# A change to a kernel

A Trainium2 kernel in Tile for eight cores. Each change is traced through the code before it is run; then its result is given, and at the end why.

## The inputs

From the reference program:

~~~python
D_MODEL = 2048
BATCH = 1
SEQ = 1024
DEPTH = 1
N_META = 16
MIX_WIDTH = D_MODEL
CONV_HEADS = 8
CONV_CH = MIX_WIDTH // 2
CONV_K = 31
POOL_WINDOWS = (2, 4, 8, 16)
POOL_GROUPS = len(POOL_WINDOWS)
POOL_CH = MIX_WIDTH - CONV_CH
POOL_GROUP_CH = POOL_CH // POOL_GROUPS
IN_COLS = 2 * CONV_CH + POOL_CH
N_EXPERT_GROUPS = 4
EXPERTS_PER_GROUP = 8
N_EXPERTS = N_EXPERT_GROUPS * EXPERTS_PER_GROUP
TOP_K = 2
EXPERT_HIDDEN = D_MODEL // 4
EXPERT_BLOCK = 128
DEEPNORM_ALPHA = (2.0 * DEPTH) ** 0.25
DEEPNORM_BETA = (8.0 * DEPTH) ** -0.25
LN_EPS = 1e-5
kernel_name = "hymba_conformer_pool_hmoe_deepnorm"
_first_inputs = setup_float32
_narrow_inputs = setup_float32
~~~

The reference program's inputs, by name, type and shape, before any split over the cores:

~~~text
x: bfloat16 [1, 1024, 2048]
meta_tokens: bfloat16 [16, 2048]
ln_in_g: bfloat16 [2048]
ln_in_b: bfloat16 [2048]
w_in: bfloat16 [1, 2048, 3072]
b_in: bfloat16 [1, 3072]
conv_w: bfloat16 [1, 31, 1, 1024]
conv_b: bfloat16 [1, 1024]
conv_ln_g: bfloat16 [1, 1024]
conv_ln_b: bfloat16 [1, 1024]
pool_w: bfloat16 [1, 4, 256, 256]
pool_b: bfloat16 [1, 4, 256]
pool_scale: bfloat16 [1, 1024]
w_out: bfloat16 [1, 2048, 2048]
b_out: bfloat16 [1, 2048]
ln_mix_g: bfloat16 [1, 2048]
ln_mix_b: bfloat16 [1, 2048]
router_group_w: bfloat16 [1, 2048, 4]
router_group_b: bfloat16 [1, 4]
router_expert_w: bfloat16 [1, 2048, 32]
router_expert_b: bfloat16 [1, 32]
w_gate: bfloat16 [1, 32, 2048, 512]
w_up: bfloat16 [1, 32, 2048, 512]
w_down: bfloat16 [1, 32, 512, 2048]
ln_ffn_g: bfloat16 [1, 2048]
ln_ffn_b: bfloat16 [1, 2048]
~~~

## The kernel

This version passes the check below. Parts that the changes do not touch are left out, as marked.

~~~python
import concourse.bass as bass
import concourse.tile as tile
from concourse import mybir
BF = mybir.dt.bfloat16
F32 = mybir.dt.float32
I32 = mybir.dt.int32
U32 = mybir.dt.uint32
ACT = mybir.ActivationFunctionType
ALU = mybir.AluOpType
GROUPS = [list(range(8))]
ALPHA = 2.0 ** 0.25
EPS = 1e-5
HALO = 30
NT = 512 + HALO
ND = 14
def input_shard_spec():
    cg = ("core_b", "hbm")
    return {
        "conv_w": (None, None, None, cg),
        "conv_b": (None, cg),
        "pool_w": (None, cg, None, None),
        "pool_b": (None, cg, None),
        "pool_scale": (None, cg),
    }
def bcast(ap, axis, n):
    v = ap.unsqueeze(axis)
    shape = list(v.shape)
    shape[axis] = n
    return v.to_broadcast(shape)
def kernel(tc, ins, outs):
    nc = tc.nc
    out = outs[0]
    pid = nc.partition_id()
    half = pid // 4
    cg = pid % 4
    dram = tc.tile_pool(name="dram", bufs=1, space=bass.MemoryType.DRAM)
    arena_p = tc.tile_pool(name="arena", bufs=1)
    keep_p = tc.tile_pool(name="keep", bufs=1)
    with dram as dr, arena_p as arena, keep_p as keep:
        K = 1024
        def at(shape, dt, name, off):
            return arena.tile(shape, dt, name=name, offset=off)
        hall = [dr.tile([1024, 1024], BF, name=f"hall{i}") for i in range(2)]
        ET = mybir.EngineType
        def after(inst, first, sync=True):
            cls = mybir.DependencyClass.Sync if sync else mybir.DependencyClass.NoSync
            tc.add_manual_dep(inst.ins, first.ins.name, mybir.DependencyInfo(cls, mybir.DependencyReason.DATA), reason="kernel order")
        xt = [at([128, 2048], BF, f"x{i}", 64 * K + 4 * K * i) for i in range(4)]
        hx = at([32, 2, 2048], BF, "hx", 132 * K)
        nc.vector.memset(hx[:, 0, :], 0.0)
        nc.scalar.dma_start(out=hx[14:30, 0, :], in_=ins["meta_tokens"][:, :])
        nc.scalar.dma_start(out=hx[0:30, 1, :], in_=ins["x"][0, 482:512, :])
        for i in range(4):
            nc.sync.dma_start(out=xt[i][:], in_=ins["x"][0, bass.ds(half * 512 + i * 128, 128), :])
        w_in = at([128, 3, 16, 256], BF, "w_in", 80 * K)
        def load_w_in():
            for j in (1, 0, 2):
                for q in range(2):
                    nc.sync.dma_start(
                        out=w_in[:, j, q * 8:(q + 1) * 8, :],
                        in_=ins["w_in"][0, q * 1024:(q + 1) * 1024, bass.ds(cg * 256 + j * 1024, 256)].rearrange("(k p) c -> p k c", p=128),
                    )
        S = {}
        def slot(i):
            S[i] = at([128, 8192], BF, f"slot{i}", 16 * i * K)
        def load(nm, e, i, dep=None):
            k = 4 if nm == "w_down" else 16
            v = S[i][:].rearrange("p (k f) -> p k f", k=k)
            hk = k // 2
            src = ins[nm][0, bass.ds(pid + 8 * e, 1)].rearrange("o (k p) f -> p (o k) f", p=128)
            for z in range(2):
                dma = nc.sync.dma_start(out=v[:, z * hk:(z + 1) * hk, :], in_=src[:, z * hk:(z + 1) * hk, :])
                if dep is not None:
                    after(dma, dep)
            return v
        def load_half(nm, e, i, z, dep):
            v = S[i][:].rearrange("p (k f) -> p k f", k=16)
            src = ins[nm][0, bass.ds(pid + 8 * e, 1)].rearrange("o (k p) f -> p (o k) f", p=128)
            dma = nc.sync.dma_start(out=v[:, z * 8:(z + 1) * 8, :], in_=src[:, z * 8:(z + 1) * 8, :])
            if dep is not None:
                after(dma, dep)
            return v
        wg, wu, wd = [None] * 4, [None] * 4, [None] * 4
        ident = keep.tile([128, 128], BF, name="ident")
        nc.gpsimd.memset(ident[:], 1.0)
        nc.gpsimd.affine_select(out=ident[:], in_=ident[:], pattern=[[1, 128]], compare_op=ALU.is_equal, fill=0.0, base=0, channel_multiplier=-1)
        identf = keep.tile([128, 128], F32, name="identf")
        nc.vector.tensor_copy(identf[:], ident[:])
        ones = keep.tile([128, 128], BF, name="ones")
        nc.vector.memset(ones[:], 1.0)
        upper = keep.tile([128, 128], BF, name="upper")
        nc.gpsimd.affine_select(out=upper[:], in_=ones[:], pattern=[[1, 128]], compare_op=ALU.is_gt, fill=0.0, base=0, channel_multiplier=-1)
        mhalf = keep.tile([128, 1], F32, name="mhalf")
        nc.vector.memset(mhalf[:], -0.5)
        it256 = keep.tile([128, 256], BF, name="it256")
        nc.gpsimd.iota(it256[:], pattern=[[1, 256]], base=0, channel_multiplier=0, allow_small_or_imprecise_dtypes=True)
        itx = keep.tile([128, 32], F32, name="itx")
        nc.gpsimd.iota(itx[:].rearrange("p (a b) -> p a b", a=8), pattern=[[1, 8], [8, 4]], base=0, channel_multiplier=0, allow_small_or_imprecise_dtypes=True)
        iR = keep.tile([128, 8], F32, name="iR")
        nc.gpsimd.iota(iR[:], pattern=[[1, 8]], base=0, channel_multiplier=0, allow_small_or_imprecise_dtypes=True)
        iP = keep.tile([128, 1], F32, name="iP")
        nc.gpsimd.iota(iP[:], pattern=[[0, 1]], base=0, channel_multiplier=1, allow_small_or_imprecise_dtypes=True)
        tab = keep.tile([128, 8], F32, name="tab")
        for g in range(4):
            nc.vector.memset(tab[:, g:g + 1], 1.0 / (2 << g))
            nc.vector.memset(tab[:, g + 4:g + 5], 1.0 / (2 << g))
        tab2 = keep.tile([128, 8], F32, name="tab2")
        nc.vector.memset(tab2[:, 0:4], 0.0)
        nc.vector.memset(tab2[:, 4:8], 1.0)
        invw = keep.tile([128, 1], F32, name="invw")
        nc.vector.tensor_copy(invw[:], tab[:, bass.ds(pid, 1)])
        mpad = keep.tile([128, 1], F32, name="mpad")
        nc.vector.tensor_copy(mpad[:], tab2[:, bass.ds(pid, 1)])
        h1 = keep.tile([128, 2048], BF, name="h1")
        own = keep.tile([128, 8], F32, name="own")
        pows = []
        def rstd_of(pool, var, n, tag):
            r = pool.tile([128, 1], F32, name="rstd" + tag)
            t = pool.tile([128, 1], F32, name="vare" + tag)
            nc.vector.tensor_scalar(out=t[:n], in0=var, scalar1=EPS, scalar2=None, op0=ALU.add)
            pows.append(nc.gpsimd.tensor_tensor(out=r[:n], in0=t[:n], in1=mhalf[:n, 0:1], op=ALU.pow))
            return r
        def ln_stats(pool, src, n, tag):
            st = pool.tile([128, 4, 6], F32, name="st" + tag)
            for c in range(4):
                nc.vector.bn_stats(out=st[:n, c, :], in_=src[:n, c * 512:(c + 1) * 512])
            mv = pool.tile([128, 2], F32, name="mv" + tag)
            nc.vector.bn_aggr(out=mv[:n], in_=st[:n])
            return mv, rstd_of(pool, mv[:n, 1:2], n, tag)
        def ln_stats_act(pool, src, junk, tag):
            s12 = pool.tile([128, 2], F32, name="s12" + tag)
            nc.scalar.activation(junk, src[:], ACT.Identity, accum_out=s12[:, 0:1])
            nc.scalar.activation(junk, src[:], ACT.Square, accum_out=s12[:, 1:2])
            mv = pool.tile([128, 2], F32, name="mv" + tag)
            nc.vector.tensor_scalar(out=mv[:], in0=s12[:], scalar1=1.0 / 2048, scalar2=None, op0=ALU.mult)
            m2 = pool.tile([128, 1], F32, name="m2" + tag)
            nc.vector.tensor_mul(m2[:], mv[:, 0:1], mv[:, 0:1])
            nc.vector.tensor_tensor(out=mv[:, 1:2], in0=mv[:, 1:2], in1=m2[:], op=ALU.subtract)
            nc.vector.tensor_scalar(out=mv[:, 1:2], in0=mv[:, 1:2], scalar1=0.0, scalar2=None, op0=ALU.max)
            return mv, rstd_of(pool, mv[:, 1:2], 128, tag)
        with tc.tile_pool(name="pa", bufs=1) as pa:
            rows = pa.tile([64, 128], BF, name="rows")
            nc.vector.memset(rows[:], 0.0)
            r0 = 0
            vec = {}
            def addrows(name, ap, n):
                nonlocal r0
                nc.sync.dma_start(out=rows[r0:r0 + n, :], in_=ap.rearrange("(n p) -> n p", p=128))
                vec[name] = r0
                r0 += n
            addrows("lig", ins["ln_in_g"][:], 16)
            addrows("lib", ins["ln_in_b"][:], 16)
            for j, nm in enumerate(("ba", "bg", "bu")):
                nc.sync.dma_start(out=rows[r0:r0 + 2, :], in_=ins["b_in"][0, bass.ds(cg * 256 + j * 1024, 256)].rearrange("(n p) -> n p", p=128))
                vec[nm] = r0
                r0 += 2
# ... lines 157 to 161 left out
            cw = pa.tile([32, 256], BF, name="cw")
            nc.sync.dma_start(out=cw[0:31, :], in_=ins["conv_w"][0, :, 0, :])
            pw = pa.tile([128, 2, 256], BF, name="pw")
            nc.sync.dma_start(out=pw[:], in_=ins["pool_w"][0, 0].rearrange("(k p) e -> p k e", p=128))
            load_w_in()
            rw = pa.tile([128, 16, 36], BF, name="rw")
            with nc.allow_non_contiguous_dma("router weights"):
                nc.sync.dma_start(out=rw[:, :, 0:4], in_=ins["router_group_w"][0].rearrange("(k p) g -> p k g", p=128))
            nc.sync.dma_start(out=rw[:, :, 4:36], in_=ins["router_expert_w"][0].rearrange("(k p) g -> p k g", p=128))
            rb = pa.tile([128, 36], BF, name="rb")
            nc.sync.dma_start(out=rb[:, 0:4], in_=ins["router_group_b"][0:1, :].to_broadcast([128, 4]))
            nc.sync.dma_start(out=rb[:, 4:36], in_=ins["router_expert_b"][0:1, :].to_broadcast([128, 32]))
            vr = keep.tile([8, 2048], BF, name="vr")
            for i, ap in enumerate((ins["ln_in_g"][:].unsqueeze(0), ins["ln_in_b"][:].unsqueeze(0), ins["b_out"][0:1, :], ins["ln_mix_g"][0:1, :],
                                    ins["ln_mix_b"][0:1, :], ins["ln_ffn_g"][0:1, :], ins["ln_ffn_b"][0:1, :])):
                nc.sync.dma_start(out=vr[i:i + 1, :], in_=ap)
            nc.sync.dma_start(out=vr[7:8, :], in_=ins["ln_ffn_b"][0:1, :])
            xo = at([128, 2048], BF, "xo", 148 * K)
            nc.sync.dma_start(out=xo[0:64, :], in_=ins["x"][0, bass.ds(pid * 64, 64), :])
            nc.sync.dma_start(out=xo[64:128, :], in_=ins["x"][0, bass.ds(pid * 64 + 512, 64), :])
            for i in range(4):
                slot(i)
            lgi = at([128, 2048], BF, "lgi", 132 * K)
            nc.sync.dma_start(out=lgi[:], in_=ins["ln_in_g"][:].unsqueeze(0).to_broadcast([128, 2048]))
            wg[0] = load("w_gate", 0, 0)
            wu[0] = load("w_up", 0, 1)
            cols = keep.tile([128, 64], F32, name="cols")
            cwT = pa.tile([128, 2, 32], BF, name="cwT")
            cwTf = pa.tile([128, 2, 32], F32, name="cwTf")
            psA = tc.tile_pool(name="psA", bufs=2, space=bass.MemoryType.PSUM)
            with psA as ps:
                hsel = at([32, 2048], BF, "hsel", 140 * K)
                junk = at([128, 2048], BF, "junk", 144 * K)
                nc.scalar.copy(hsel[:30].unsqueeze(1), hx[:30, bass.ds(half, 1), :])
                srcs = [(xt[0], 128, 0), (hsel, 30, 0), (xt[1], 128, 0), (xt[2], 128, 1), (xt[3], 128, 1)]
# ... lines 197 to 202 left out
                tp0 = ps.tile([128, 64], BF, name="tp0", tag="tp")
                nc.tensor.transpose(tp0[:], rows[:], ident[:64, :64])
                nc.vector.tensor_copy(cols[:], tp0[:])
                for ct in range(2):
                    tp1 = ps.tile([128, 32], BF, name="tp1", tag="tp")
# ... lines 208 to 210 left out
                warm = ps.tile([128, 512], F32, name="warm", tag="c")
                for i in range(24):
                    nc.tensor.matmul(warm[:], lhsT=ident[:], rhs=xt[0][:, 0:512], start=True, stop=True)
                def col(name, i=0):
                    return cols[:, vec[name] + i:vec[name] + i + 1]
                pbs = pa.tile([128, 2], F32, name="pbs")
                nc.vector.tensor_mul(pbs[:], cols[:, vec["pb"]:vec["pb"] + 2], cols[:, vec["ps"]:vec["ps"] + 2])
                hT = at([128, 16, NT], BF, "hT", 104 * K)
                NA = 286
                NH = NT // 2
                def turn_in(kts, late):
                    for kt in kts:
                        tp = ps.tile([128, NA], BF, name="tpx", tag="tp")
                        ks = slice(kt * 128, (kt + 1) * 128)
                        if late:
                            cut, base = slice(NA, NT), 0
                        else:
                            cut, base = slice(0, NA), 30
                            nc.tensor.transpose(tp[:, 0:30], hsel[:30, ks], ident[:30, :30])
                        for i in range(2):
                            nc.tensor.transpose(tp[:, base + i * 128:base + 128 + i * 128], xt[2 * late + i][:, ks], ident[:])
                        n = cut.stop - cut.start
                        if kt % 2 == 0:
                            nc.scalar.activation(hT[:, kt, cut], tp[:, :n], ACT.Identity, bias=col("lib", kt), scale=col("lig", kt))
                        else:
                            nc.vector.tensor_scalar(out=hT[:, kt, cut], in0=tp[:, :n], scalar1=col("lig", kt), scalar2=col("lib", kt), op0=ALU.mult, op1=ALU.add)
                def proj_half(p, j, ct, s):
                    for kt in range(16):
                        nc.tensor.matmul(p[:, s, :NH], lhsT=w_in[:, j, kt, ct * 128:(ct + 1) * 128],
                                         rhs=hT[:, kt, s * NH:(s + 1) * NH], start=(kt == 0), stop=(kt == 15))
                def proj(j, ct):
                    p = ps.tile([128, 2, 512], F32, name="pj", tag="big")
                    for s in range(2):
                        proj_half(p, j, ct, s)
                    return p
                turn_in(range(16), 0)
                pg0 = ps.tile([128, 2, 512], F32, name="pj", tag="big")
                proj_half(pg0, 1, 0, 0)
                turn_in(range(16), 1)
                proj_half(pg0, 1, 0, 1)
                diag = at([128, 2, 31 - ND, 128], BF, "diag", 121 * K)
                for ct in range(2):
                    dg = nc.gpsimd.tensor_tensor(
# ... lines 254 to 257 left out
                sel = pa.tile([8, 9, 128], BF, name="sel")
                self_ = keep.tile([8, 2, 128], BF, name="self_")
# ... lines 260 to 265 left out
                nc.vector.tensor_add(sel[:, 7, :], sel[:, 7, :], sel[:, 2, :])
                res = at([128, 2048], F32, "res", 152 * K)
                def residual():
                    mvo, rso = ln_stats_act(pa, xo, junk[:], "o")
                    ro = pa.tile([128, 2], F32, name="ro")
                    nc.vector.tensor_scalar(out=ro[:, 0:1], in0=rso[:], scalar1=ALPHA, scalar2=None, op0=ALU.mult)
                    nc.vector.scalar_tensor_tensor(out=ro[:, 1:2], in0=mvo[:, 0:1], scalar=-1.0, in1=ro[:, 0:1], op0=ALU.mult, op1=ALU.mult)
                    nc.scalar.activation(res[:], xo[:], ACT.Identity, bias=ro[:, 1:2], scale=ro[:, 0:1])
                    nc.gpsimd.tensor_tensor(out=res[:], in0=res[:], in1=lgi[:], op=ALU.mult)
                wo = [None] * 4
                def load_wo(q, off, dep=None, zs=(0, 1)):
                    if 0 in zs:
                        wo[q] = at([128, 4, 2048], BF, f"wo{q}", off * K)
                    for z in zs:
                        dma = nc.sync.dma_start(out=wo[q][:, 2 * z:2 * z + 2, :], in_=ins["w_out"][0, q * 512 + z * 256:q * 512 + (z + 1) * 256, :].rearrange("(k p) c -> p k c", p=128))
                        if dep is not None:
                            after(dma, dep)
                load_wo(2, 64)
                wg[1] = load("w_gate", 1, 2)
                send = pa.tile([128, 8, 4, 64], BF, name="send")
                d = pa.tile([128, 2, 512], BF, name="d")
                onesf = pa.tile([128, NT], BF, name="onesf")
# ... lines 288 to 290 left out
                for ct in range(2):
                    pg = proj(1, ct) if ct else pg0
                    sig = pa.tile([128, 2, NH], BF, name="sig")
                    nc.scalar.activation(sig[:], pg[:, :, :NH], ACT.Sigmoid, bias=col("bg", ct))
                    pv = proj(0, ct)
                    v = pa.tile([128, NT], BF, name=f"v{ct}")
                    nc.vector.scalar_tensor_tensor(out=v[:].rearrange("p (a b) -> p a b", a=2), in0=pv[:, :, :NH], scalar=col("ba", ct), in1=sig[:], op0=ALU.add, op1=ALU.mult)
                    nc.vector.tensor_scalar(out=v[:, 0:14], in0=v[:, 0:14], scalar1=mpad[:], scalar2=None, op0=ALU.mult)
                    acc = pa.tile([128, 512], F32, name=f"acc{ct}", tag=f"t2{ct}")
# ... lines 300 to 306 left out
                for ct in range(2):
                    pu = proj(2, ct)
                    u = pa.tile([128, NT], F32, name="u")
                    nc.scalar.activation(u[:].rearrange("p (a b) -> p a b", a=2), pu[:, :, :NH], ACT.Identity, bias=col("bu", ct))
                    cs = pa.tile([128, NT + 1], F32, name="cs")
                    nc.vector.memset(cs[:, 0:1], 0.0)
                    nc.vector.tensor_tensor_scan(out=cs[:, 1:NT + 1], data0=onesf[:], data1=u[:], initial=0.0, op0=ALU.mult, op1=ALU.add)
                    win = pa.tile([128, 512], F32, name="win", tag="t2a")
                    nc.gpsimd.tensor_tensor(out=win[:], in0=cs[:, 31:543], in1=cs[:, bass.ds(31 - wwin, 512)], op=ALU.subtract)
                    nc.vector.scalar_tensor_tensor(out=d[:, ct, :], in0=win[:], scalar=invw[:], in1=u[:, 30:], op0=ALU.mult, op1=ALU.subtract)
                dm = pa.tile([1, 8], F32, name="dm")
                nc.scalar.activation(dm[:, 0:1], u[0:1, 0:1], ACT.Sqrt, scale=0.0)
                for ct in range(2):
                    pc = ps.tile([128, 512], F32, name="pc", tag="c")
# ... lines 321 to 323 left out
                for et in range(2):
                    pp = ps.tile([128, 512], F32, name="pp", tag="c")
                    for ct in range(2):
                        nc.tensor.matmul(pp[:], lhsT=pw[:, ct, et * 128:(et + 1) * 128], rhs=d[:, ct, :], start=(ct == 0), stop=(ct == 1))
                    nc.scalar.activation(send[:, :, 2 + et, :], pp[:].rearrange("p (s t) -> p s t", s=8), ACT.Identity, bias=pbs[:, et:et + 1], scale=col("ps", et))
            load_wo(3, 80)
            load_wo(0, 96, zs=(0,))
            recv = pa.tile([128, 8, 4, 64], BF, name="recv")
            with tc.collective(replica_groups=GROUPS, shared_outs=[recv[:]], sems=1) as cc:
                (s0,) = cc.sems
                inc = cc.remote_dma_broadcast_einops(recv[:], send[:], remote_sem=s0, rearrange="R p S c t -> S p R c t")
                cc.wait_inc(s0, inc, acquire=[recv[:]])
            psB = tc.tile_pool(name="psB", bufs=1, space=bass.MemoryType.PSUM, reuse_waits="tile")
            with psB as ps:
                mixg = at([128, 2048], BF, "mixg", 144 * K)
                mixb = at([128, 2048], BF, "mixb", 148 * K)
                pm = [ps.tile([128, 512], F32, name=f"pm{n}") for n in range(4)]
                for n in range(4):
                    sl = slice(n * 512, (n + 1) * 512)
                    for i, dst in ((3, mixg), (4, mixb)):
                        pb_ = ps.tile([128, 512], F32, name="pbv", tag="s", bufs=2)
                        nc.tensor.matmul(pb_[:], lhsT=sel[:, i, :], rhs=vr[:, sl], start=True, stop=True)
                        nc.scalar.copy(dst[:, sl], pb_[:])
                    nc.tensor.matmul(pm[n][:], lhsT=sel[:, 7, :], rhs=vr[:, sl], start=True, stop=False)
                    nc.tensor.matmul(pm[n][:], lhsT=sel[:, 8, :], rhs=vr[:, sl], start=False, stop=False)
                sq = pa.tile([128, 8, 128], BF, name="sq", tag="t21")
                rv = recv[:].rearrange("p r c t -> p r (c t)")
                nc.vector.tensor_mul(sq[:], rv[:, :, 0:128], rv[:, :, 0:128])
                yp = pa.tile([128, 4, 2, 2, 64], BF, name="yp", tag="t2a")
# ... lines 353 to 358 left out
                pst = ps.tile([128, 2, 128], F32, name="pst", tag="s", bufs=2)
# ... lines 360 to 363 left out
                mu = pa.tile([128, 128], F32, name="mu")
                nc.vector.tensor_scalar(out=mu[:], in0=pst[:, 0, :], scalar1=1.0 / 1024, scalar2=None, op0=ALU.mult)
                musq = pa.tile([128, 128], F32, name="musq", tag="m128")
                nc.vector.tensor_mul(musq[:], mu[:], mu[:])
                var = pa.tile([128, 128], F32, name="var")
                nc.vector.scalar_tensor_tensor(out=var[:], in0=pst[:, 1, :], scalar=1.0 / 1024, in1=musq[:], op0=ALU.mult, op1=ALU.subtract)
                nc.vector.tensor_scalar(out=var[:], in0=var[:], scalar1=0.0, scalar2=EPS, op0=ALU.max, op1=ALU.add)
                rsd = pa.tile([128, 128], F32, name="rsd", tag="m128")
                nc.scalar.activation(var[:], var[:], ACT.Sqrt)
                nc.scalar.activation(dm[:, 3:4], var[0:1, 0:1], ACT.Silu, scale=0.0)
                nc.vector.reciprocal(rsd[:], var[:])
                z = at([128, 2, 4, 2, 64], F32, "z", 128 * K)
                for h in range(2):
                    m_b = bcast(bcast(mu[:, h * 64:(h + 1) * 64], 1, 2), 1, 4)
# ... lines 378 to 381 left out
                yc = pa.tile([128, 8, 2, 64], BF, name="yc", tag="t20")
                for kt in range(8):
                    nc.scalar.activation(yc[:, kt], z[:, :, kt // 2, kt % 2, :], ACT.Silu, bias=col("clb", kt), scale=col("clg", kt))
                nc.scalar.activation(dm[:, 1:2], yc[0:1, 7, 0, 0:1], ACT.Exp, scale=0.0)
                for kt in range(8, 16):
                    for n in range(4):
# ... lines 388 to 394 left out
                st = pa.tile([128, 4, 6], F32, name="stm")
                for n in range(4):
                    sl = slice(n * 512, (n + 1) * 512)
                    for kt in range(4, 8):
                        nc.tensor.matmul(pm[n][:], lhsT=yc[:, kt], rhs=wo[1][:, kt % 4, sl], start=False, stop=(kt == 7))
                    nc.vector.tensor_tensor(out=res[:, sl], in0=pm[n][:], in1=res[:, sl], op=ALU.add)
                    nc.vector.bn_stats(out=st[:, n, :], in_=res[:, sl])
                mvm = pa.tile([128, 2], F32, name="mvm")
                nc.vector.bn_aggr(out=mvm[:], in_=st[:])
                rsm = rstd_of(pa, mvm[:, 1:2], 128, "m")
                nmm = pa.tile([128, 1], F32, name="nmm")
                nc.vector.scalar_tensor_tensor(out=nmm[:], in0=mvm[:, 0:1], scalar=-1.0, in1=rsm[:], op0=ALU.mult, op1=ALU.mult)
                nc.scalar.activation(res[:, 1536:2048], res[:, 1536:2048], ACT.Identity, bias=nmm[:], scale=rsm[:])
                h1T = at([128, 16, 128], BF, "h1T", 136 * K)
                def ag_send(cc, sem, q):
                    hv = hall[q][:, :]
                    return cc.remote_dma_broadcast_einops(hv, h1[:, q * 1024:(q + 1) * 1024], remote_sem=sem, repeat="R p f -> S (R p) f")
                hvs = [hall[q][:, :] for q in range(2)]
                for q in range(2):
                    for c in range(2):
                        sl = slice(q * 1024 + c * 512, q * 1024 + (c + 1) * 512)
                        if q == 1 and c == 1:
                            nc.gpsimd.tensor_mul(res[:, sl], res[:, sl], mixg[:, sl])
                            nc.gpsimd.tensor_add(h1[:, sl], res[:, sl], mixb[:, sl])
                            continue
                        nc.vector.scalar_tensor_tensor(out=res[:, sl], in0=res[:, sl], scalar=mvm[:, 0:1], in1=mixg[:, sl], op0=ALU.subtract, op1=ALU.mult)
                        nc.vector.scalar_tensor_tensor(out=h1[:, sl], in0=res[:, sl], scalar=rsm[:], in1=mixb[:, sl], op0=ALU.mult, op1=ALU.add)
                    if q == 0:
                        with tc.collective(replica_groups=GROUPS, shared_outs=[hvs[0]], sems=1) as cc:
                            inc = ag_send(cc, cc.sems[0], 0)
                            cc.wait_inc(cc.sems[0], inc, acquire=[hvs[0]])
                    tq = ps.tile([128, 8, 128], BF, name="tq", bufs=2)
                    for k in range(8):
# ... lines 428 to 430 left out
                plg = ps.tile([128, 36], F32, name="plg", tag="s", bufs=2)
                for kt in range(16):
                    nc.tensor.matmul(plg[:], lhsT=h1T[:, kt, :], rhs=rw[:, kt, :], start=(kt == 0), stop=(kt == 15))
                lg = pa.tile([128, 40], F32, name="lg")
# ... lines 435 to 438 left out
                gm = pa.tile([128, 8], F32, name="gm")
                gi = pa.tile([128, 8], U32, name="gi")
                nc.vector.max(out=gm[:], in_=lg[:, 0:8])
                nc.vector.max_index(out=gi[:], in_max=gm[:], in_values=lg[:, 0:8])
                gif = pa.tile([128, 1], F32, name="gif")
                nc.vector.tensor_copy(gif[:], gi[:, 0:1])
                pen = pa.tile([128, 4], F32, name="pen")
                nc.vector.tensor_scalar(out=pen[:], in0=iR[:, 0:4], scalar1=gif[:], scalar2=-1e30, op0=ALU.not_equal, op1=ALU.mult)
                em = pa.tile([128, 4, 8], F32, name="em")
                nc.vector.tensor_tensor(out=em[:], in0=lg[:, 8:40].rearrange("p (a b) -> p a b", a=4), in1=bcast(pen[:], 2, 8), op=ALU.add)
                emf = em[:].rearrange("p a b -> p (a b)")
                et8 = pa.tile([128, 8], F32, name="et8")
                ei8 = pa.tile([128, 8], U32, name="ei8")
                nc.vector.max(out=et8[:], in_=emf)
                nc.vector.max_index(out=ei8[:], in_max=et8[:], in_values=emf)
                ef = pa.tile([128, 2], F32, name="ef")
                nc.vector.tensor_copy(ef[:], ei8[:, 0:2])
                ngm = pa.tile([128, 2], F32, name="ngm")
                nc.vector.tensor_scalar(out=ngm[:, 0:1], in0=gm[:, 0:1], scalar1=-1.0, scalar2=None, op0=ALU.mult)
                nc.vector.tensor_scalar(out=ngm[:, 1:2], in0=et8[:, 0:1], scalar1=-1.0, scalar2=None, op0=ALU.mult)
                eg = pa.tile([128, 4], F32, name="eg")
                gs = pa.tile([128, 1], F32, name="gs")
                nc.scalar.activation(eg[:], lg[:, 0:4], ACT.Exp, bias=ngm[:, 0:1], accum_out=gs[:])
                p2 = pa.tile([128, 1], F32, name="p2")
                nc.scalar.activation(p2[:], et8[:, 1:2], ACT.Exp, bias=ngm[:, 1:2])
                den = pa.tile([128, 1], F32, name="den")
                nc.vector.scalar_tensor_tensor(out=den[:], in0=p2[:], scalar=1.0, in1=gs[:], op0=ALU.add, op1=ALU.mult)
                g12 = pa.tile([128, 2], F32, name="g12")
                nc.vector.reciprocal(g12[:, 0:1], den[:])
                nc.vector.tensor_mul(g12[:, 1:2], g12[:, 0:1], p2[:])
                G = pa.tile([128, 32], F32, name="G")
                G2 = pa.tile([128, 32], F32, name="G2")
# ... lines 471 to 473 left out
                gsum = pa.tile([128, 8], F32, name="gsum")
                nc.vector.tensor_reduce(out=gsum[:], in_=G[:].rearrange("p (a b) -> p a b", a=8), axis=mybir.AxisListType.X, op=ALU.add)
                pgt = ps.tile([32, 128], F32, name="pgt", tag="s", bufs=2)
                nc.tensor.transpose(pgt[:], G[:], identf[:])
                GT = pa.tile([32, 128], F32, name="GT")
                nc.vector.tensor_copy(GT[:], pgt[:])
                nc.vector.tensor_scalar(out=own[:], in0=gsum[:], scalar1=0.0, scalar2=None, op0=ALU.is_gt)
                nc.scalar.activation(dm[:, 2:3], p2[0:1, :], ACT.Silu, scale=0.0)
                GrT = keep.tile([32, 128], F32, name="GrT")
                with tc.collective(replica_groups=GROUPS, shared_outs=[hvs[1], GrT[:]], sems=2) as cc:
                    s2, s1 = cc.sems
                    inc2 = cc.remote_dma_broadcast_einops(GrT[:], GT[:], remote_sem=s2, rearrange="R (S e) t -> S (R e) t", sizes={"e": 4})
                    inc1 = ag_send(cc, s1, 1)
                    cc.wait_inc(s2, inc2, acquire=[GrT[:]])
                    cc.wait_inc(s1, inc1, acquire=[hvs[1]])
        with tc.tile_pool(name="pb", bufs=1, reuse_waits="tile") as pb, tc.tile_pool(name="psC", bufs=1, space=bass.MemoryType.PSUM, reuse_waits="tile") as ps:
            for i in (6, 7, 8):
                slot(i)
            def small(shape, name, dt=F32):
                return keep.tile(shape, dt, name=name)
            pgr = ps.tile([128, 8, 4], F32, name="pgr", tag="tp", bufs=2)
# ... lines 495 to 499 left out
            ppx = ps.tile([128, 2, 8, 4], F32, name="ppx", tag="tp", bufs=2)
# ... lines 501 to 527 left out
            xT = [pb.tile([128, 16, 256], BF, name=f"xT{e}") if e < 2 else at([128, 16, 256], BF, f"xT{e}", (128 + 8 * e) * K) for e in range(4)]
            hb = pb.tile([128, 4, 4, 256], BF, name="hb")
            rf = small([1, 2, 4], "rf")
            ri = small([1, 2, 4], "ri", I32)
            def counts():
                nc.vector.tensor_scalar(out=rf[:, 0, :], in0=cnt[:], scalar1=1.0, scalar2=256.0, op0=ALU.max, op1=ALU.min)
                nc.vector.tensor_scalar(out=rf[:, 1, :], in0=cnt[:], scalar1=128.0, scalar2=511.0, op0=ALU.is_gt, op1=ALU.mult)
                nc.vector.tensor_scalar(out=rf[:, 1, :], in0=rf[:, 1, :], scalar1=1.0, scalar2=None, op0=ALU.add)
                nc.vector.tensor_copy(ri[:], rf[:])
            def index_set(tag):
                return {"g": small([128, 4, 2], "gidx" + tag, U32), "s": small([128, 4, 2], "sidx" + tag, U32), "w": small([128, 4, 2], "gate" + tag),
                        "ix": small([128, 4, 2, 5], "ix" + tag), "t": small([128, 4, 2], "tok" + tag), "i": small([128, 4, 2], "inv" + tag), "sc": ([], [])}
            def onehot(e):
                return xT[2 + e // 2][:].rearrange("p (z r) c -> p z r c", z=2)[:, e % 2]
            def index(e, p_, d_):
# ... lines 543 to 545 left out
                pix = ps.tile([128, 2, 8], F32, name="pix", tag="tp", bufs=2)
# ... lines 547 to 556 left out
            def gather(e, b, d_, xg):
                for h in range(2):
                    last = nc.gpsimd.indirect_dma_start(out=xg[:, h * 1024:(h + 1) * 1024], out_offset=None, in_=hall[h][:, :],
                                                        in_offset=bass.IndirectOffsetOnAxis(ap=d_["g"][:, e, b:b + 1], axis=0))
                return last
            def turn(e, b, xg):
                for q in range(2):
                    tq = ps.tile([128, 8, 128], BF, name="tq2", tag="tp", bufs=2)
                    for k in range(8):
                        kt = q * 8 + k
                        nc.tensor.transpose(tq[:, k, :], xg[:, kt * 128:(kt + 1) * 128], ident[:])
                    if q:
                        nc.scalar.copy(xT[e][:, q * 8:(q + 1) * 8, b * 128:(b + 1) * 128], tq[:])
                    else:
                        nc.vector.tensor_copy(xT[e][:, q * 8:(q + 1) * 8, b * 128:(b + 1) * 128], tq[:])
            def load_counts():
                sh, sh2 = [], [[], [], [], []]
                _, ns = nc.values_load_multi_w_load_instructions(ri[0:1, 0, :], engines=[ET.PE], min_val=1, max_val=256, skip_runtime_bounds_check_because="clamped to 1..256 above")
                for e in range(4):
                    r = nc.tensor.shape_register(e)
                    nc.tensor.move_shape([r], [[(1, ns[e])]])
                    sh.append(r)
                load_wide(sh2, [(ET.PE, nc.tensor)])
                return sh, sh2
            def load_wide(sh2, engs):
                _, n2s = nc.values_load_multi_w_load_instructions(ri[0:1, 1, :], engines=[t for t, _ in engs], min_val=1, max_val=512, skip_runtime_bounds_check_because="1 or 512 by construction")
                for e in range(4):
                    for _, eng in engs:
                        r = eng.shape_register(4 + e)
                        eng.move_shape([r], [[(1, n2s[e])]])
                        sh2[e].append(r)
            VA = [(ET.DVE, nc.vector), (ET.Activation, nc.scalar)]
            def gate_up(e, sh):
                for m2 in range(2):
                    pp = []
                    for wx in (wg[e], wu[e]):
                        p = ps.tile([128, 2, 256], F32, name="pgu", tag="mm", bufs=6)
# ... lines 594 to 596 left out
                                o, x = p[:, mi, :], xT[e][:, kt, :]
                                if kt:
                                    o, x = o.shape_from_register(sh[e]), x.shape_from_register(sh[e])
                                nc.tensor.matmul(o, lhsT=wx[:, kt, m * 128:(m + 1) * 128], rhs=x, start=(kt == 0), stop=(kt == 15))
                        pp.append(p)
                    sg = pb.tile([128, 2, 256], BF, name="sg", bufs=2)
                    nc.scalar.activation(sg[:], pp[0][:], ACT.Silu)
                    nc.vector.tensor_tensor(out=hb[:, e, 2 * m2:2 * m2 + 2, :], in0=pp[1][:], in1=sg[:], op=ALU.mult)
            def down(h, e, sh2, d_):
                for b in range(2):
                    yb = xT[b][:, 4 * e:4 * e + 4, :].rearrange("p a c -> p (a c)")
                    pe, dv, ac = sh2[e]
                    for n in range(2):
                        c = (2 * h + n) * 512
                        p = ps.tile([128, 512], F32, name="py", tag="mm", bufs=6)
                        for k in range(4):
                            o, x = p[:], wd[e][:, k, c:c + 512]
                            if b:
                                o, x = o.shape_from_register(pe), x.shape_from_register(pe)
                            nc.tensor.matmul(o, lhsT=hb[:, e, k, b * 128:(b + 1) * 128], rhs=x, start=(k == 0), stop=(k == 3))
                        src, dst = p[:], yb[:, n * 512:(n + 1) * 512]
                        if n:
                            if b:
                                src, dst = src.shape_from_register(ac), dst.shape_from_register(ac)
                            nc.scalar.activation(dst, src, ACT.Identity, scale=d_["w"][:, e, b:b + 1])
                        else:
                            if b:
                                src, dst = src.shape_from_register(dv), dst.shape_from_register(dv)
                            nc.vector.tensor_scalar(out=dst, in0=src, scalar1=d_["w"][:, e, b:b + 1], scalar2=None, op0=ALU.mult)
                    sc = nc.gpsimd.indirect_dma_start(out=hall[h][:, :], out_offset=bass.IndirectOffsetOnAxis(ap=d_["s"][:, e, b:b + 1], axis=0),
                                                      in_=yb, in_offset=None, bounds_check=1023, oob_is_err=False)
                    for other in d_["sc"][h]:
                        tc.declare_no_dep(sc.ins, other, reason="a token has one slot per core, so the scatters write different rows")
                    d_["sc"][h].append(sc.ins)
            def early(dep, dep2, dep3):
                load_half("w_up", 2, 5, 1, dep)
                wg[3] = load("w_gate", 3, 6, dep2)
                dep = dep3
                wu[3] = load("w_up", 3, 7, dep)
                wd[0] = load("w_down", 0, 8, dep)
            def late(e):
                if e == 0:
                    wd[1] = load("w_down", 1, 0)
                    wd[2] = load("w_down", 2, 1)
                else:
                    wd[3] = load("w_down", 3, 2)
            main = index_set("m")
            more = index_set("x")
            held = [[hb[:, 2 * b:2 * b + 2].rearrange("p a k c -> p (a k c)") for b in range(2)]]
            for e in (2, 3):
                held.append([xT[e][:].rearrange("p (z r) c -> p z (r c)", z=2)[:, b] for b in range(2)])
            held.append([pb.tile([128, 2048], BF, name=f"xg{b}")[:] for b in range(2)])
            index(0, pos, main)
            for b in range(2):
                gather(0, b, main, held[0][b])
            counts()
            nmain = load_counts()
            for e in (1, 2, 3):
                index(e, pos, main)
                if e == 1:
                    g1 = [gather(1, b, main, held[1][b]) for b in range(2)][1]
            load_wide(nmain[1], VA)
            big = nc.values_load(cmi[0:1, 0:1], min_val=0, max_val=1279, skip_runtime_bounds_check_because="a count of 1024 tokens plus 255 at most")
            with tc.If(big > 511):
                pos2 = small([128, 8, 4], "pos2")
                nc.vector.tensor_copy(pos2[:], pos[:])
                nc.vector.tensor_copy(cnt2[:], cnt[:])
                with tc.For_i(0, big // 256 - 1, 1):
                    nc.vector.tensor_scalar(out=cnt[:], in0=cnt[:], scalar1=-256.0, scalar2=None, op0=ALU.add)
                    nc.vector.tensor_scalar(out=pos2[:], in0=pos2[:], scalar1=-256.0, scalar2=None, op0=ALU.add)
                    early(None, None, None)
                    counts()
                    for e in range(4):
                        index(e, pos2, more)
                    sh, sh2 = load_counts()
                    load_wide(sh2, VA)
                    for e in range(4):
                        for b in range(2):
                            xg = hb[:, 2 * b:2 * b + 2].rearrange("p a k c -> p (a k c)")
                            gather(e, b, more, xg)
                            turn(e, b, xg)
                    for e in range(4):
                        gate_up(e, sh)
                        if e < 2:
                            late(e)
                    for h in range(2):
                        for e in range(4):
                            down(h, e, sh2, more)
                    load("w_gate", 0, 0)
                    load("w_up", 0, 1)
                    load("w_gate", 1, 2)
                    for e in range(2):
                        for b in range(2):
                            gather(e, b, main, held[e][b])
                nc.vector.tensor_copy(cnt[:], cnt2[:])
                counts()
                load_wide(load_counts()[1], VA)
            sh, sh2 = nmain
            g2, g3 = [[gather(e, b, main, held[e][b]) for b in range(2)][1] for e in (2, 3)]
            early(g1, g2, g3)
            for e in range(2):
                for b in range(2):
                    turn(e, b, held[e][b])
            for e in range(4):
                gate_up(e, sh)
                if e < 2:
                    late(e)
                    for b in range(2):
                        turn(e + 2, b, held[e + 2][b])
            ffng = at([128, 2048], BF, "ffng", 48 * K)
            ffnb = at([128, 2048], BF, "ffnb", 52 * K)
            for n in range(4):
                sl = slice(n * 512, (n + 1) * 512)
                for i, dst in ((5, ffng), (6, ffnb)):
                    pb_ = ps.tile([128, 512], F32, name="pbf", tag="tp", bufs=2)
                    nc.tensor.matmul(pb_[:], lhsT=self_[:, i - 5, :], rhs=vr[:, sl], start=True, stop=True)
                    nc.scalar.copy(dst[:, sl], pb_[:])
            pick = at([128, 8, 128], BF, "pick", 68 * K)
            for r in range(8):
                nc.vector.tensor_scalar(out=pick[:, r, :], in0=ident[:], scalar1=own[:, r:r + 1], scalar2=None, op0=ALU.mult)
            for e in range(4):
                down(0, e, sh2, main)
            with tc.tile_pool(name="pc", bufs=1, reuse_waits="tile") as pc:
                r2 = at([128, 2048], F32, "r2", 56 * K)
                stz = pc.tile([128, 4, 6], F32, name="stz")
                ys = [at([128, 8, 1024], BF, f"ys{h}", (96 + 16 * h) * K) for h in range(2)]
                with tc.collective(replica_groups=GROUPS, shared_outs=[ys[0][:], ys[1][:]], shared_ins=[hall[0][:], hall[1][:]], sems=2) as cc:
                    incs = []
                    for h in range(2):
                        if h == 1:
                            for e in range(4):
                                down(1, e, sh2, main)
                        incs.append(cc.remote_dma_broadcast_einops(ys[h][:], hall[h][:, :], remote_sem=cc.sems[h], rearrange="R (S t) d -> S t R d"))
                    for h in range(2):
                        cc.wait_inc(cc.sems[h], incs[h], acquire=[ys[h][:]])
                for h in range(2):
                    for n in range(2):
                        p = ps.tile([128, 512], F32, name="psum", tag="mm", bufs=6)
                        for r in range(8):
                            nc.tensor.matmul(p[:], lhsT=pick[:, r, :], rhs=ys[h][:, r, n * 512:(n + 1) * 512], start=(r == 0), stop=(r == 7))
                        c = 2 * h + n
                        sl = slice(c * 512, (c + 1) * 512)
                        nc.vector.scalar_tensor_tensor(out=r2[:, sl], in0=h1[:, sl], scalar=ALPHA, in1=p[:], op0=ALU.mult, op1=ALU.add)
                        nc.vector.bn_stats(out=stz[:, c, :], in_=r2[:, sl])
                mv2 = pc.tile([128, 2], F32, name="mv2")
                nc.vector.bn_aggr(out=mv2[:], in_=stz[:])
                rs2 = rstd_of(pc, mv2[:, 1:2], 128, "z")
                nmr = pc.tile([128, 1], F32, name="nmr")
                nc.vector.scalar_tensor_tensor(out=nmr[:], in0=mv2[:, 0:1], scalar=-1.0, in1=rs2[:], op0=ALU.mult, op1=ALU.mult)
                fin = at([128, 2048], BF, "fin", 64 * K)
                ev = [at([128, 8, 1024], BF, f"ev{q}", (128 + 16 * q) * K) for q in range(2)]
                for q in range(2):
                    for c in range(2):
                        sl = slice((2 * q + c) * 512, (2 * q + c + 1) * 512)
                        nc.scalar.activation(r2[:, sl], r2[:, sl], ACT.Identity, bias=nmr[:], scale=rs2[:])
                        nc.vector.tensor_mul(r2[:, sl], r2[:, sl], ffng[:, sl])
                        nc.vector.tensor_add(fin[:, sl], r2[:, sl], ffnb[:, sl])
                with tc.collective(replica_groups=GROUPS, shared_outs=[ev[0][:], ev[1][:]], sems=2) as cc:
                    for q in range(2):
                        inc = cc.remote_dma_broadcast_einops(ev[q][:], fin[:, q * 1024:(q + 1) * 1024], remote_sem=cc.sems[q], repeat="R p f -> S p R f")
                        cc.wait_inc(cc.sems[q], inc, acquire=[ev[q][:]])
                for q in range(2):
                    for h in range(2):
                        nc.sync.dma_start(out=out[0, h * 512:(h + 1) * 512, q * 1024:(q + 1) * 1024].rearrange("(r t) d -> t r d", r=8), in_=ev[q][h * 64:(h + 1) * 64, :, :])
~~~

## The check

Each version is built for the chip and then run in the instruction-level simulator with its race detector on. The run must end, and the outputs must be finite and agree with the reference within bounds. A version can fail by a data race, a semaphore race, a deadlock, NaN or inf, wrong values, a read of memory that it has not written, or a refusal by the build. The simulator fills memory that was never written with NaN and refuses most reads of bytes that still belong to an earlier tile. Tile gives a tile its slot at its first write; tiles of one tag take their slots in the order in which the code first writes them, while other ready work may be reordered; a deadlock over slots is found when the kernel is built.

## Change 1, to the kernel above

~~~diff
--- before.py
+++ after.py
@@ -1,6 +1,7 @@
 import concourse.bass as bass
 import concourse.tile as tile
 from concourse import mybir
+from concourse.libnrt import PhysicalAddress, get_dma_mask_from_physical, logical_to_physical_core_id
 BF = mybir.dt.bfloat16
 F32 = mybir.dt.float32
 I32 = mybir.dt.int32
@@ -744,17 +745,25 @@
                 nmr = pc.tile([128, 1], F32, name="nmr")
                 nc.vector.scalar_tensor_tensor(out=nmr[:], in0=mv2[:, 0:1], scalar=-1.0, in1=rs2[:], op0=ALU.mult, op1=ALU.mult)
                 fin = at([128, 2048], BF, "fin", 64 * K)
-                ev = [at([128, 8, 1024], BF, f"ev{q}", (128 + 16 * q) * K) for q in range(2)]
-                for q in range(2):
-                    for c in range(2):
-                        sl = slice((2 * q + c) * 512, (2 * q + c + 1) * 512)
-                        nc.scalar.activation(r2[:, sl], r2[:, sl], ACT.Identity, bias=nmr[:], scale=rs2[:])
-                        nc.vector.tensor_mul(r2[:, sl], r2[:, sl], ffng[:, sl])
-                        nc.vector.tensor_add(fin[:, sl], r2[:, sl], ffnb[:, sl])
-                with tc.collective(replica_groups=GROUPS, shared_outs=[ev[0][:], ev[1][:]], sems=2) as cc:
-                    for q in range(2):
-                        inc = cc.remote_dma_broadcast_einops(ev[q][:], fin[:, q * 1024:(q + 1) * 1024], remote_sem=cc.sems[q], repeat="R p f -> S p R f")
-                        cc.wait_inc(cc.sems[q], inc, acquire=[ev[q][:]])
-                for q in range(2):
+                ev = at([128, 8, 2048], BF, "ev", 128 * K)
+                for c in range(4):
+                    sl = slice(c * 512, (c + 1) * 512)
+                    nc.scalar.activation(r2[:, sl], r2[:, sl], ACT.Identity, bias=nmr[:], scale=rs2[:])
+                    nc.vector.tensor_mul(r2[:, sl], r2[:, sl], ffng[:, sl])
+                    nc.vector.tensor_add(fin[:, sl], r2[:, sl], ffnb[:, sl])
+                with tc.collective(replica_groups=GROUPS, shared_outs=[ev[:]], sems=4) as cc:
+                    for arm in tc.SwitchCoreId([ET.Pool], n=256):
+                        base = arm.logical - arm.logical % 8
+                        phys = [logical_to_physical_core_id(base + r, arm.node_id_4) for r in range(8)]
+                        mask = [get_dma_mask_from_physical(p, phys[0]) for p in phys]
+                        me = arm.logical % 8
+                        to = PhysicalAddress.from_phys(phys[0], node_id=arm.node_id_4)
+                        for c in range(4):
+                            sl = slice(c * 512, (c + 1) * 512)
+                            cc.remote_dma(ev[:, me, sl], fin[:, sl], remote_sem=cc.sems[c], pid=to.pnc, routing_id=to.rid, dma_engine_mask=mask[me])
+                        if me == 0:
+                            for c in range(4):
+                                cc.wait_inc(cc.sems[c], sum(bin(m).count("1") for m in mask), acquire=[ev[:, :, c * 512:(c + 1) * 512]])
+                for c in range(4):
                     for h in range(2):
-                        nc.sync.dma_start(out=out[0, h * 512:(h + 1) * 512, q * 1024:(q + 1) * 1024].rearrange("(r t) d -> t r d", r=8), in_=ev[q][h * 64:(h + 1) * 64, :, :])
+                        nc.sync.dma_start(out=out[0, h * 512:(h + 1) * 512, c * 512:(c + 1) * 512].rearrange("(r t) d -> t r d", r=8), in_=ev[h * 64:(h + 1) * 64, :, c * 512:(c + 1) * 512])
~~~

### Trace

1. Hunks in the diff's order.
   - Import: adds `PhysicalAddress`, `get_dma_mask_from_physical` and `logical_to_physical_core_id`.
   - Tile: `ev[0]` and `ev[1]` (two tiles of [128, 8, 1024]) become one `ev` of [128, 8, 2048] at 128 K.
   - Normalisation: the q/c nest becomes a flat loop over four 512-column chunks of `r2`, `ffng`, `ffnb`, `fin`.
   - Collective: `sems=2` becomes `sems=4`. Two `remote_dma_broadcast_einops` become a switch on core id on Pool, with four `cc.remote_dma` calls per arm.
   - Waits: `cc.wait_inc` now stands under `if me == 0:`.
   - Stores: four chunks by two halves, eight DMAs, all from `ev`.

2. Space and placement. `ev` takes 8 × 2048 × 2 = 32,768 bytes per partition, 128 K to 160 K. The old pair took 16 K each over the same span. `fin` is at 64 K to 68 K, `r2` at 56 K to 64 K, and `ys` at 96 K to 128 K. None of these overlaps `ev`, so this closes.

3. Earlier owners of the span. `slot(8)` lies at 16 × 8 = 128 K to 144 K and holds `wd[0]`. `xT[2]` lies at (128 + 16) K = 144 K, for 16 × 256 × 2 = 8 K, and `xT[3]` at 152 K to 160 K. Together they cover all of `ev`. Their last readers are `down(1, 0, …)` for `wd[0]`, and `gate_up` for `xT[2]` and `xT[3]` (its omitted lines are not relied on). The old `ev` pair displaced the same three tiles.

4. Normalisation loop. Old (q, c) = (0,0), (0,1), (1,0), (1,1) gives columns 0, 512, 1024, 1536. The new c = 0..3 gives the same four slices. Each keeps the ScalarE affine, VectorE multiply and VectorE add in order, and writes `fin[:, sl]` in bf16. `fin` is fully written, 4 × 512 = 2048 columns. Closed.

5. Shapes of the sends. On core me = 0, chunk 0: source `fin[:, 0:512]`, destination `ev[:, 0, 0:512]`, both [128, 512]. On me = 3, chunk 2: `fin[:, 1024:1536]` to `ev[:, 3, 1024:1536]`. On me = 7, chunk 3: the last 512 columns of row 7. Eight senders × four chunks fill all [8, 2048] on the receiver, each element once. The old pattern `R p f -> S p R f` also put sender R in middle index R. The layout agrees.

6. Where do the sends go? `to = PhysicalAddress.from_phys(phys[0], node_id=arm.node_id_4)` is computed from `phys[0]` in every arm, not from a loop over receivers. There is one `cc.remote_dma` per chunk, with `pid=to.pnc`. So `ev` is written only on the core with me = 0. The old broadcast had `S` as a result axis, so that each of the eight cores received its own copy.

7. Wait count on core 0. For chunk c the wait is `sum(bin(m).count("1") for m in mask)`, over the eight senders' masks, and each sender uses its own `mask[me]`. If each engine in a mask adds one to `cc.sems[c]`, the total is matched exactly. The Trainium skill's page on DMA says each participating engine's last descriptor is an ordered increment, landing after that engine's data. A separate semaphore per chunk avoids the counts of two in-flight DMAs mixing, which that page warns of. The amount `cc.remote_dma` adds is not printed, so it cannot be confirmed, but no contradicting line shows.

8. Is a send ordered before its wait on core 0? The core's own four sends stand before its four waits, so it does not block itself. The other cores' sends do not read core 0's `ev`. Any ready handshake belongs to the collective and is not printed. No cycle is visible in the printed lines.

9. Cores 1 to 7 after the switch. Under `if me == 0:` the arms for me = 1..7 contain no `wait_inc` and no acquire of `ev`. No remote DMA targets their `ev`. No local instruction writes it: the only names that write `ev` are the four `remote_dma` calls, and their bytes land on core 0.

10. The stores. `for c in range(4): for h in range(2): nc.sync.dma_start(out=out[...], in_=ev[h * 64:(h + 1) * 64, :, c * 512:(c + 1) * 512])` is outside both the switch and the `me == 0` test. It therefore runs on all eight cores. On core 1 the first store reads partitions 0..63, `ev[0:64, :, 0:512]`, bytes in 128 K to 160 K. That core never received anything into those bytes.

11. What do those bytes hold on core 1? By step 3, `wd[0]` weights at 128 K to 144 K and the transposed expert inputs `xT[2]`, `xT[3]` above. Tile gives a tile its slot at its first write, and on this core no write to `ev` ever executes. The question is whether `shared_outs=[ev[:]]` alone makes the span count as written. It names a destination for remote writers; it moves no data. Either the bytes still belong to the earlier tiles and the simulator refuses the read, or the span was claimed and nothing was ever put there.

12. Could the store be harmless on those cores? If the comparison used only core 0's `out`, the values stored elsewhere would not matter for agreement. The printed check does not say which cores' outputs are compared. The read of memory not written is a failure by itself under the check, whichever output is compared, provided all eight simulated cores are watched.

13. Core 0 stores. `ev[h * 64:(h + 1) * 64, :, c * 512:…]` is [64, 8, 512], against `out` rows h × 512 to h × 512 + 511 viewed as t = 64, r = 8, d = 512. First trip c = 0, h = 0: rows 0..511, columns 0..511. Last, c = 3, h = 1: rows 512..1023, columns 1536..2047. Core r owns rows r × 64 and 512 + r × 64, as the `xo` loads state. Core 0's result is correct.

14. Removed waits. On cores 1..7 the old per-half waits ordered arrivals before stores; both went away with the broadcast. No arrival remains there, so this leaves no racing write, only absent data. `fin` has no later writer, so its outgoing reads need no further protection.

15. Weighing. Core 0's path holds as far as printed. The certain defect on every schedule is on cores 1..7: unconditional stores read an `ev` that no instruction or peer wrote, over bytes of `wd[0]`, `xT[2]`, `xT[3]`. That should be met as a refused read at the first such store. If the collective marks the span as owned, the stale contents would instead show as wrong output on those cores, or pass unnoticed if only core 0 is compared. The forecast is a read of bytes never written for that tile.

Verdict before the run: it reads memory that it has not written, or goes out of bounds (chance of passing: 32 in 100).

### Result

The version read memory that it had not written, or went out of bounds.

~~~text
concourse.bass_interp.WorkerFailure: Worker process crashed during simulation: 2 (exit code 1), 4 (exit code 1), 5 (exit code 1), 6 (exit code 1), 7 (exit code 1), 8 (exit code 1)
Worker 2 raised RuntimeError: Attempt to read data for sbuf tensor ev_3871 (id: 201) accessed memory that's potentially conflicting with
- slot8_1122 (line 43, id: 139)
- xT2_1161 (line 43, id: 153)
- xT3_1162 (line 43, 
~~~

## Trying a fix

Steps 9 to 11 found it. The read of `ev_3871` is the unguarded store of `ev`, over bytes of `slot8_1122`, `xT2_1161` and `xT3_1162`, in worker 2's run. The message is cut. Only the core that receives may run the stores.

~~~diff
--- before.py
+++ after.py
@@ -765,5 +765,6 @@
                             for c in range(4):
                                 cc.wait_inc(cc.sems[c], sum(bin(m).count("1") for m in mask), acquire=[ev[:, :, c * 512:(c + 1) * 512]])
-                for c in range(4):
-                    for h in range(2):
-                        nc.sync.dma_start(out=out[0, h * 512:(h + 1) * 512, c * 512:(c + 1) * 512].rearrange("(r t) d -> t r d", r=8), in_=ev[h * 64:(h + 1) * 64, :, c * 512:(c + 1) * 512])
+                with tc.If(pid < 1):
+                    for c in range(4):
+                        for h in range(2):
+                            nc.sync.dma_start(out=out[0, h * 512:(h + 1) * 512, c * 512:(c + 1) * 512].rearrange("(r t) d -> t r d", r=8), in_=ev[h * 64:(h + 1) * 64, :, c * 512:(c + 1) * 512])
~~~

With the eight stores under `pid < 1`, cores 1 to 7 read no byte of `ev`, and core 0 still waits for each chunk through the acquires. No space is added. The main risk is a comparison that reads `out` of every core, which would find it unwritten on seven. A lesser risk is the comparison on `pid` or the count that `cc.remote_dma` adds, which the refused read may have hidden. Chance of passing: 62 in 100.

The patched version passed the check.

The run confirms that guarding the eight stores with `pid < 1` clears the refused read and that the check accepts `out` left unwritten on seven cores; it was not run on a chip. The patch cures the fault and keeps the change's gather, but gives up any output on those cores. Sending `fin` to every core, with a wait there, would supply `ev` on all of them, but would no longer be a send to one core.

## Why change 1 failed

The rule comes from the code and the message: for most reads, the bytes that a core reads under an SBUF tile's name need a write to that tile on that same core, by an instruction there or by a peer's delivery, and a delivery to another core does not count. Before the change, the `S` axis of the broadcast gave all eight cores both halves of `ev`, and that, with the acquires that ordered the stores after the arrivals, made the unguarded stores safe.

On a chip (not run) nothing in the printed code would refuse the read; stale bytes would be stored to the other cores' `out`. That harms a result only if those outputs are used.

The trace in hindsight. The forecast was right, and steps 9 to 11 decided it. Step 8's "stand before its four waits" is a needless reason: `cc.wait_inc` by default executes nothing. Step 11's question is settled: `shared_outs=[ev[:]]` did not make the bytes count as written, since the message still names the earlier tiles. Step 12's doubt is mostly settled: the patched version stores nothing on seven cores and passes, so their `out` is likely not compared. Step 7 left open the count added by `cc.remote_dma`; the patched version keeps the same wait sums and passes, so they are counts that the sends reach. Step 14 misses that the stores, standing after the join, still wait on every core for the largest count over the arms, which the join makes up where an arm announces none; such a wait brings no data. No second fault showed.

To carry over. When a broadcast to all cores becomes a send to one, check every later unguarded read of the destination on the cores that no longer receive, and ask which local instruction or peer's send writes those bytes there under that tile.
